# A change to a kernel

A Trainium2 kernel in raw Bass. Each change is traced through the code before it is run; then its result is given, and at the end why.

## The inputs

From the reference program:

~~~python
D_MODEL = 2048
BATCH = 1
SEQ = 256
DEPTH = 1
CHUNK = 64
N_MEM = 256
N_BRANCH = 3
D_CONV = D_MODEL // 2
CONV_WIDTH = 31
ATTN_HEAD_DIM = 64
D_ATTN = D_MODEL // 2
N_ATTN_HEADS = D_ATTN // ATTN_HEAD_DIM
LEFT_CHUNKS = 8
BAND = LEFT_CHUNKS + 1
MAX_REL = 256
N_MEM_HEADS = 4
D_MEM = D_MODEL // 2
MEM_HEAD_DIM = D_MEM // N_MEM_HEADS
D_FF = ((8 * D_MODEL // 3 + 255) // 256) * 256
FFN_CONV_WIDTH = 3
D_IN = 2 * D_CONV + 3 * D_ATTN + D_MEM + N_BRANCH * D_MODEL
SPLITS = (2 * D_CONV, 2 * D_CONV + 3 * D_ATTN, 2 * D_CONV + 3 * D_ATTN + D_MEM)
EPS = 1e-6
NEG_INF = -1e30
HEAD_DIM = 64
N_MIXERS = 4
HEADS_PER_MIXER = 8
GROUP_WIDTH = HEADS_PER_MIXER * HEAD_DIM
MIX_WIDTH = N_MIXERS * GROUP_WIDTH
N_HEADS_TOTAL = N_MIXERS * HEADS_PER_MIXER
SCALE = HEAD_DIM ** -0.5
REL_BUCKETS = 32
REL_MAX_DIST = 2048
DILATED_CONFIGS = ((128, 1), (512, 4), (2048, 16))
SWA_WINDOW = 128
SWA_KV_HEADS = 2
MOBA_BLOCK = 256
MOBA_TOPK = 3
NSA_KV_HEADS = 2
NSA_CMP_BLOCK = 32
def setup_inputs(seed=0):
    out = dict(first_inputs(seed))
    for name, value in second_inputs(seed + 1).items():
        if name != "x":
            out[name + "_2"] = value
    return out
def setup_inputs(seed=0):
    import zlib
    import numpy as np
    out = dict(_drawn_inputs(seed))
    spreads = {}
    factors = {'mem_norm_g': 7.987,
     'gate_b': 2.787,
     'conv_b': 2.804,
     'conv_ln_b': 5.496,
     'rel_bias': 4.691,
     'ffn_conv_b': 2.709,
     'norm1_g_2': 8.0,
     'norm2_g_2': 3.362,
     'nsa_pe_k_2': 8.0,
     'nsa_cmp_w1_k_2': 2.932,
     'nsa_cmp_w2_k_2': 2.779,
     'sinks_2': 64.0,
     'mix_norm_g_2': 8.0,
     'final_g_2': 7.968}
    for name, (base, spread) in spreads.items():
        noise = np.random.default_rng([zlib.crc32(name.encode()), seed]).standard_normal(out[name].shape)
        drawn = base * np.exp(spread * noise) if base else spread * noise
        out[name] = __import__('jax').numpy.asarray(drawn.astype(out[name].dtype))
    for name, factor in factors.items():
        out[name] = (out[name] * factor).astype(out[name].dtype)
    return out
~~~

## The kernel

This version passes the check below. Parts that the changes do not touch are left out, as marked.

~~~python
from contextlib import ExitStack, contextmanager
import numpy as np
import concourse.bass as bass
from concourse import mybir
F32 = mybir.dt.float32
F32R = mybir.dt.float32r
U32 = mybir.dt.uint32
ALU = mybir.AluOpType
ACT = mybir.ActivationFunctionType
AX = mybir.AxisListType
P = 128
S = 256
D = 2048
DC = D // P
HALF = D // 2
HC = HALF // P
TAPS = 31
PAD = TAPS - 1
DFF = 5632
FC = DFF // P
G1 = FC // 4
NE = 16
EPS = 1e-6
NEG = -1e30
NCMP = (S - 32) // 16 + 1
RAW = 2
SPL = 4
AHEAD = SPL - 1
POOLC = 75
PHASES = [("km", HC, "A"), ("vm", HC, "A"), ("qm", HC, "A"), ("q", HC, "A"), ("k", HC, "A"),
# ... lines 31 to 34 left out
def owners():
    own = ""
    for _, n, who in PHASES:
        if who:
            own += who * n
        else:
            own += "A" * 8 + "AAAADDDDAAAA" * (n // 12 - 1) + "DDDD"
    return own
OWN = owners()
NT = len(OWN)
BASE = {}
_at = 0
for _name, _n, _ in PHASES:
    BASE[_name] = _at
    _at += _n
PARAMS = [("mem_norm_g", 16), ("mix_norm_g", 16), ("ffn_norm_g", 16), ("final_norm_g", 16),
# ... lines 51 to 53 left out
PCOL = {}
# ... lines 55 to 58 left out
NPAR = _at
class Tile:
    def __init__(self, k, i=None, n=0, body=None):
        self.k, self.i, self.n, self.body = k, i, n, k if body is None else body
    def __add__(self, m):
        return Tile(self.k + m, self.i, self.n, self.body)
    def plus(self, value, slope):
        return value if self.i is None else value + slope * self.i
    def count(self):
        return self.plus(self.k + 1, self.n)
    def emptied(self, who):
        if self.i is None:
            return OWN[:max(self.k + 1, 0)].count(who)
        each = OWN[self.body:self.body + self.n].count(who)
        if each == 0:
            return OWN[:self.k + 1 + self.n].count(who)
        return OWN[:self.k + 1 + self.n].count(who) - each + each * self.i
class Tally:
    def __init__(self, sem):
        self.sem, self.n, self.i, self.per = sem, 0, None, 0
    def value(self):
        return self.n if self.i is None else self.n + self.per * self.i
    def add(self, ins):
        ins.then_inc(self.sem, 1)
        self.n += 1
        return self.value()
    @contextmanager
    def loop(self, i, per, rounds):
        self.i, self.per, began = i, per, self.n
        yield
        assert self.n - began == per, (self.n - began, per)
        self.i, self.n = None, began + per * rounds
def wait(eng, sem, value):
    if not isinstance(value, int) or value > 0:
        eng.wait_ge(sem, value)
KV_ORDER = [0, 4, 1, 5, 2, 6, 3, 7]
MEM_UNITS = [dict(kind="mem", q=2 * h, k=2 * h, v=2 * h) for h in range(4)]
LOCAL_UNITS = [dict(kind="local", q=h // 2, half=h % 2, k=h // 2, v=h // 2, head=h) for h in range(16)]
# ... lines 97 to 112 left out
SECOND_UNITS = second_units()
ALL_UNITS = MEM_UNITS + LOCAL_UNITS + SECOND_UNITS
def bias_dmas(unit):
    return {"mem": 0, "cmp": 0, "local": 4}.get(unit["kind"], 2)
def bias_total(u):
    return sum(bias_dmas(x) for x in ALL_UNITS[u % 2:u + 1:2])
NORMS = [("mem", 16), ("x", 16), ("lnmean", 8), ("lnvar", 8), ("ffn", 16), ("final", 16),
         ("norm1", 16), ("mixa", 4), ("mixb", 4), ("mixc", 4), ("mixd", 4), ("norm2", 16), ("final2", 16)]
NORM_AT = {n: k for k, (n, _) in enumerate(NORMS)}
# ... lines 122 to 129 left out
SPLITS = [("mem", 16), ("x", 16), ("oa", 8), ("om", 8), ("cv", 8), ("merged", 16), ("ffn", 16),
          ("norm1", 16), ("mixa", 4), ("mixb", 4), ("mixc", 4), ("mixd", 4), ("norm2", 16)]
SPLIT_AT, _at = {}, 0
for _name, _n in SPLITS:
    SPLIT_AT[_name] = (_at, _n)
    _at += _n
def split_end(name):
    return sum(SPLIT_AT[name])
ADA_STEPS = {2: 1, 3: 2, 4: 3, 5: 4, 8: 5, 9: 6, 10: 7, 11: 8}
def build(nc, tiles, ada_tiles, x_d, mem_d, params_d, rel_rev, onehot_d, maskrow_d, ident_d,
          cmpmask_d, tab_d, sinks_d, rbias_d, router_d, gd_d, w1_d, w2_d, pe_d, grp_d, out, fbias_d, comb_d):
    with ExitStack() as ctx:
        def sb(name, shape, dt=F32):
            return ctx.enter_context(nc.sbuf_tensor(name, shape, dt))
        def ps(name, shape):
            return ctx.enter_context(nc.psum_tensor(name, shape, F32))
        def sem(name):
            return ctx.enter_context(nc.semaphore(name))
# ... lines 148 to 164 left out
        cact = sb("cact", [P, DC])
# ... lines 166 to 173 left out
        emptied = {"A": sem("sums_emptied_act"), "D": sem("sums_emptied_dve")}
        L = {n: sem(f"loaded_{n}") for n in
             ("par", "mem", "x", "x_again", "ident", "tables", "sinks", "w1", "cmp", "gd", "router", "comb")}
        names = ["ones_set", "squares_ready", "sums_part", "variance_ready", "std_ready", "normed_ready",
                 "act_hi_ready", "act_lo_ready", "scores_ready", "max_ready", "exp_ready", "recip_ready",
                 "probs_ready", "probs_transposed", "probs_copied", "pv_ready", "head_out", "centered",
                 "conv_in", "conv_done", "dve_step", "merged_ready", "taps_done",
                 "silu_done", "pairs_read", "hidden_hi", "hidden_lo", "ada_used", "ada_summed",
                 "ada_sums", "ada_copied", "bias_rows", "bias_rows_copied",
                 "bias_rows_stored", "gd_hi", "gd_lo", "gd_sums", "gd_ready", "cmp_in", "cmp_hidden",
                 "cmp_gelu", "cmp_tanh", "cmp_out", "cmp_ready", "cv_silu", "router_hi",
                 "router_lo", "router_sums", "affinity", "combine", "combine_tr", "combine_copied",
                 "combine_stored", "y_ready", "output_stored", "final_ready", "masks_set", "c_act",
                 "first_out", "mean_sums", "cmp_sums", "cmp_out_used"]
        W = {n: sem(n) for n in names}
        bias_landed = [sem(f"bias_landed{i}") for i in range(2)]
        ada_landed = [sem(f"ada_landed{i}") for i in range(2)]
        def pc(name, j=None, n=1):
            at, width = PCOL[name]
            if j is None:
                return par[:, at:at + width]
            return par[:, at + j:at + j + n] if isinstance(j, int) else par[:, bass.ds(j + at, n)]
        def chunks(a, n):
            return pool[:, a:a + n, :]
        def flat(a, n):
            return pool[:, a:a + n, :].rearrange("p c s -> p (c s)")
        X, MEMX, KM, VM = 0, 16, 32, 40
        QM, Q, CV = 48, 56, 64
        K, V = 16, 24
        SQ = 64
        SQLN = 48
        GLU = 44
        B0, B1, B2 = 0, 16, 32
        H = 32
        ADA, ADACC = 0, 16
        US, YS, HF = 20, 25, 48
        PRE = 0
        Q2, K2, V2, W1, KP = 0, 16, 48, 64, 30
        SC1, SC2 = (0, 8, 12), (60, 28, 68)
        Y, COMB, ES = 0, 16, 52
        GDRAW, RRAW = 60, 60
        slots = flat(CV, 11)[:, 0:(HC + 1) * (S + PAD)].rearrange("p (c s) -> p c s", c=HC + 1)
        hp = slots[:, 1:HC + 1, :]
        cv = slots[:, 0:HC, 0:S]
        def one(name, src, c):
            return cv[:, c, :] if name in ("cv", "lnvar") else pool[:, src + c, :]
        us = flat(US, 5)[:, 0:4 * (S + 2)].rearrange("p (c s) -> p c s", c=4)
        _cols = [0]
        def col(n):
            _cols[0] += n
            return small[:, _cols[0] - n:_cols[0]]
# ... lines 225 to 237 left out
        def gate_col(part, qt, j):
            return gd[:, 24 * qt + j:24 * qt + j + 1]
# ... lines 240 to 242 left out
            def load_tile(t):
                wait(sp, lo_done, (t + -RAW).count())
                sp.dma_start(raw[:, t.k % RAW, :], tiles[t.k if t.i is None else t.i * t.n + t.k])\
                    .then_inc(landed[t.k % RAW], 16)
            def toeplitz(dst, dram, base, rows, cols, slot):
                sp.dma_start(dst, bass.AP(dram.tensor, base, [[dram.shape[2] - 1, rows], [1, cols]]))\
                    .then_inc(bias_landed[slot], 16)
# ... lines 250 to 264 left out
            def load_tiles(first, end):
                with sp.Fori(0, (end - first) // 4) as i:
                    for k in range(4):
                        load_tile(Tile(first + k, i, 4))
# ... lines 269 to 285 left out
        def _(act):
            def split(t):
                if t.i is None and t.k >= NT:
                    return
                wait(act, used, (t + -SPL).count())
                act.wait_ge(landed[t.k % RAW], t.plus(16 * (t.k // RAW + 1), 16 * (t.n // RAW)))
                nc.scalar.activation(w_hi[:, t.k % SPL, :], raw[:, t.k % RAW, :], ACT.Copy).then_inc(hi_done, 1)
            def sums(t, n=S):
                act.wait_ge(used, t.count())
                return psT[:, t.k % 2, 0:n]
            def linear(name, n, dest, scale):
                peeled = 4 if name == "km" else 0
                for k in range(peeled):
                    split(Tile(k + AHEAD))
                    nc.scalar.activation(pool[:, dest + k, :], sums(Tile(k)), ACT.Copy, scale=scale)\
                        .then_inc(emptied["A"], 1)
                with act.Fori(0, (n - peeled) // 4) as i:
                    for k in range(4):
                        t = Tile(BASE[name] + peeled + k, i, 4)
                        split(t + AHEAD)
                        nc.scalar.activation(pool[:, bass.ds(i * 4 + (dest + peeled + k), 1), :], sums(t), ACT.Copy,
                                             scale=scale).then_inc(emptied["A"], 1)
            def others(name, n):
                with act.Fori(0, n // 4) as i:
                    for k in range(4):
                        split(Tile(BASE[name] + k, i, 4) + AHEAD)
            def norm(name, src, sq=SQ):
                n = dict(NORMS)[name]
                for g in range(n // 4):
                    at = SQ_AT[name] + g
                    wait(act, W["sums_part"], at - 1)
                    nc.scalar.activation(chunks(sq + 4 * (at % 2), 4), (cv[:, 4 * g:4 * g + 4, :] if name == "lnvar" else chunks(src + 4 * g, 4)),
                                         ACT.Square).then_inc(W["squares_ready"], 1)
                act.wait_ge(W["variance_ready"], NORM_AT[name] + 1)
                nc.scalar.activation(var[:, :], var[:, :], ACT.Sqrt).then_inc(W["std_ready"], 1)
            def hi(name, src, dst, bias=None, pre=None):
                for c in range(SPLIT_AT[name][1]):
                    if pre:
                        act.wait_ge(W["normed_ready"], PRE_AT[pre] + c + 1)
                    nc.scalar.activation(a_hi[:, dst + c, :], one(name, src, c), ACT.Identity,
                                         bias=zero if bias is None else bias[:, c:c + 1])\
                        .then_inc(W["act_hi_ready"], 1)
# ... lines 328 to 379 left out
            with act.Fori(0, HC // 2) as i:
                for k in range(4):
# ... lines 382 to 385 left out
                    nc.scalar.activation(pool[:, GLU + k, :], sums(t), ACT.Copy if k % 2 else ACT.Sigmoid)\
                        .then_inc(emptied["A"], 1)
            act.wait_ge(W["head_out"], 20)
            act.wait_ge(W["conv_in"], 2 + HC)
            with act.Fori(0, 4) as i:
                for k in range(12):
                    t = Tile(BASE["gates"] + k, i, 12)
                    split(t + AHEAD)
                    nc.scalar.activation(pool[:, bass.ds(12 * i + k, 1), :], sums(t), ACT.Sigmoid,
                                         bias=pc("gate_b", 12 * i + k)).then_inc(emptied["A"], 1)
            hi("oa", Q, 8)
            hi("om", QM, 0)
# ... lines 398 to 401 left out
            for c in range(HC):
                act.wait_ge(W["normed_ready"], PRE_AT["lnvar"] + c + 1)
                nc.scalar.activation(cv[:, c, :], cv[:, c, :], ACT.Silu,
                                     bias=pc("ln_b", c)).then_inc(W["cv_silu"], 1)
            act.wait_ge(W["cv_silu"], HC)
            act.wait_ge(used, BASE["ym"])
# ... lines 408 to 411 left out
            hi("merged", B1, 0)
            others("wo", DC)
            act.wait_ge(emptied["D"], OWN[:BASE["ffn"]].count("D"))
            norm("ffn", H)
            act.wait_ge(used, BASE["ffn"])
            hi("ffn", PRE, 0, pre="ffn")
            def ffn_up(t, g, half, row):
                for k in range(4):
                    split(t + k + AHEAD)
                    f = 8 * g + (4 * half + k)
                    if k % 2 == 0:
                        act.wait_ge(W["pairs_read"], 4 * g + (2 * half + k // 2 + 1))
                    src = sums(t + k)
                    nc.scalar.activation(us[:, k, 2:2 + S], src, ACT.Copy)
                    nc.scalar.activation(pool[:, YS + k, :], src, ACT.Identity, scale=row("fconv_w", 2 * 88 + f),
                                         bias=row("fconv_b", f)).then_inc(emptied["A"], 1)
                    if k % 2:
                        act.wait_ge(W["taps_done"], 8 * g + (4 * half + k + 1))
                        nc.scalar.activation(pool[:, YS + k, :], pool[:, YS + k, :], ACT.Silu)\
                            .then_inc(W["silu_done"], 1)
            def expert_up(t, g, half, row):
                for k in range(4):
                    split(t + k + AHEAD)
                    if k % 2 == 0:
                        act.wait_ge(W["pairs_read"], 4 * g + (4 * G1 + 2 * half + k // 2 + 1))
                    nc.scalar.activation(pool[:, ES + k, :], sums(t + k), ACT.Copy if k % 2 else ACT.Silu)\
                        .then_inc(emptied["A"], 1)
            def hidden_hi(t, g, before):
                act.wait_ge(W["pairs_read"], 4 * g + (4 * before + 6))
                act.wait_ge(used, t.count())
                nc.scalar.activation(h_hi[:, :, :], chunks(HF, 4), ACT.Copy).then_inc(W["hidden_hi"], 1)
            def groups(name, up, n, before):
                b = BASE[name]
                for half in range(2):
                    up(Tile(b + 4 * half), 0, half, pc)
                hidden_hi(Tile(b + 7), 0, before)
                with act.Fori(0, n - 1) as i:
                    t = Tile(b + 8, i, 12)
                    up(t, i + 1, 0, pc)
                    for k in range(4):
                        split(t + 4 + k + AHEAD)
                    up(t + 8, i + 1, 1, pc)
                    hidden_hi(t + 11, i + 1, before)
                for k in range(4):
                    split(Tile(b + 12 * n - 4 + k) + AHEAD)
            act.wait_ge(L["par"], 16)
            nc.scalar.activation(cact[:, :], pc("c"), ACT.Silu).then_inc(W["c_act"], 1)
            groups("ffn", ffn_up, G1, 0)
            act.wait_ge(emptied["D"], OWN[:BASE["q2"]].count("D"))
            norm("final", H)
            act.wait_ge(W["normed_ready"], PRE_AT["norm1"])
            norm("norm1", H)
            act.wait_ge(used, BASE["q2"])
            hi("norm1", PRE, 0, bias=mod[:, 0:16], pre="norm1")
            linear("q2", 16, Q2, 1.0 / 8)
# ... lines 467 to 469 left out
            hflat = h_hi[:, :, :].rearrange("p c s -> p (c s)")
            nc.scalar.activation(hflat[:, 0:384], flat(GDRAW, 2)[:, 0:384], ACT.Copy).then_inc(W["gd_hi"], 1)
            for k in range(4):
                t = Tile(BASE["mixed2"] + k)
                split(t + AHEAD)
                nc.scalar.activation(pool[:, V2 + 8 + k, :], sums(t), ACT.Copy).then_inc(emptied["A"], 1)
            act.wait_ge(W["gd_sums"], 1)
            nc.scalar.activation(gd, psO[:, 0:48], ACT.Sigmoid).then_inc(W["gd_ready"], 1)
# ... lines 478 to 487 left out
            others("wout", DC)
            act.wait_ge(emptied["D"], OWN[:BASE["moe"]].count("D"))
            norm("norm2", H)
            act.wait_ge(used, BASE["moe"])
            hi("norm2", PRE, 0, bias=mod[:, 48:64], pre="norm2")
            act.wait_ge(L["router"], 16)
            nc.scalar.activation(hflat[:, 0:256], flat(RRAW, 1)[:, 0:256], ACT.Copy).then_inc(W["router_hi"], 1)
            act.wait_ge(W["router_sums"], 1)
            nc.scalar.activation(aff, psO[:, 0:32], ACT.Sigmoid).then_inc(W["affinity"], 1)
            act.wait_ge(W["combine_tr"], 1)
            nc.scalar.activation(pool[0:NE, RRAW + 2, :], psP[0:NE, 0:S], ACT.Copy).then_inc(W["combine_copied"], 1)
            groups("moe", expert_up, NE, G1)
            act.wait_ge(W["first_out"], DC)
            norm("final2", H)
        @block.tensor
        def _(pe):
            def begin(t):
                pe.wait_ge(lo_done, t.count())
                for who in "AD":
                    wait(pe, emptied[who], (t + -2).emptied(who))
            def three(ps_out, w, x_hi, x_lo, k, first, last):
                slot = w.k % SPL
                wh, wl = w_hi[:, slot, k * P:k * P + P], w_lo[:, slot, k * P:k * P + P]
                nc.tensor.matmul(ps_out, wh, x_hi, start=first, stop=False)
                nc.tensor.matmul(ps_out, wh, x_lo, start=False, stop=False)
                return nc.tensor.matmul(ps_out, wl, x_hi, start=False, stop=last)
            def feature_major(t):
                begin(t)
                for k in range(DC):
                    last = three(psT[:, t.k % 2, 0:S], t, a_hi[:, k, :], a_lo[:, k, :], k, k == 0, k == DC - 1)
                last.then_inc(used, 1)
            def token_major(t):
                begin(t)
                slot = t.k % SPL
                for tt in range(2):
                    dst = psT[:, t.k % 2, tt * P:tt * P + P]
                    for k in range(DC):
                        xh, xl = a_hi[:, k, tt * P:tt * P + P], a_lo[:, k, tt * P:tt * P + P]
                        wh, wl = w_hi[:, slot, k * P:k * P + P], w_lo[:, slot, k * P:k * P + P]
                        nc.tensor.matmul(dst, xh, wh, start=k == 0, stop=False)
                        nc.tensor.matmul(dst, xh, wl, start=False, stop=False)
                        last = nc.tensor.matmul(dst, xl, wh, start=False, stop=k == DC - 1)
                last.then_inc(used, 1)
            def half_width(t, a):
                begin(t)
                for n in range(2):
                    for k in range(HC):
                        last = three(psT[:, t.k % 2, n * S:n * S + S], t, a_hi[:, a + k, :], a_lo[:, a + k, :],
                                     HC * n + k, k == 0, k == HC - 1)
                last.then_inc(used, 1)
            def down(t):
                begin(t)
                for n in range(4):
                    for k in range(4):
                        last = three(psT[:, t.k % 2, n * S:n * S + S], t, h_hi[:, k, :], h_lo[:, k, :],
                                     4 * n + k, k == 0, k == 3)
                last.then_inc(used, 1)
            def tiles_of(name, n, multiply, *args):
                peeled = 4 if name in ("km", "ya") else 0
                for k in range(peeled):
                    multiply(Tile(BASE[name] + k), *args)
                with pe.Fori(0, (n - peeled) // 4) as i:
                    for k in range(4):
                        multiply(Tile(BASE[name] + peeled + k, i, 4), *args)
            def norm(name, sq=SQ):
                n = dict(NORMS)[name]
                wait(pe, W["variance_ready"], NORM_AT[name])
                for g in range(n // 4):
                    at = SQ_AT[name] + g
                    pe.wait_ge(W["squares_ready"], at + 1)
                    for c in range(4):
                        last = nc.tensor.matmul(psN, ones[:, :], pool[:, sq + 4 * (at % 2) + c, :],
                                                start=g == 0 and c == 0, stop=g == n // 4 - 1 and c == 3)
                    last.then_inc(W["sums_part"], 1)
            def outs_before(units, u):
                return sum(x.get("part") in (None, 2) for x in units[:u])
# ... lines 564 to 638 left out
            tiles_of("v", HC, token_major)
            pe.wait_ge(emptied["A"], BASE["glu"])
            attend(LOCAL_UNITS, 4, SC1, Q, K, V, 4)
            tiles_of("glu", 2 * HC, feature_major)
# ... lines 643 to 657 left out
            norm("ffn")
            pe.wait_ge(W["act_lo_ready"], split_end("ffn"))
            def ada_reduce(g):
                pe.wait_ge(W["ada_used"], 8 * g + 8)
                for m in range(8):
                    last = nc.tensor.matmul(psP[:, m:m + 1], flat(ADACC, 4)[:, m * P:m * P + P], ones[:, 0:1],
                                            start=True, stop=True)
                last.then_inc(W["ada_sums"], 1)
            def groups(name, n, before, ada):
                b = BASE[name]
                for k in range(8):
                    feature_major(Tile(b + k))
                with pe.Fori(0, n - 1) as i:
                    t = Tile(b + 8, i, 12)
                    for k in range(4):
                        feature_major(t + k)
                        if ada and k == 0:
                            ada_reduce(i)
                    pe.wait_ge(W["hidden_lo"], i + (before + 1))
                    for k in range(4):
                        down(t + 4 + k)
                    for k in range(4):
                        feature_major(t + 8 + k)
                if ada:
                    ada_reduce(n - 1)
                pe.wait_ge(W["hidden_lo"], before + n)
                for k in range(4):
                    down(Tile(b + 12 * n - 4 + k))
                if ada:
                    ada_reduce(n)
            groups("ffn", G1, 0, True)
            pe.wait_ge(L["tables"], 48)
            pe.wait_ge(W["ada_copied"], G1 + 1)
            nc.tensor.matmul(psP[0:32, :], flat(Q2, 1)[0:32, 0:32], flat(Q2 + 1, 2)[0:32, :], start=True, stop=True)\
                .then_inc(W["bias_rows"], 1)
            norm("final")
            norm("norm1")
            pe.wait_ge(W["act_lo_ready"], split_end("norm1"))
            tiles_of("q2", 16, feature_major)
            tiles_of("k2", 12, feature_major)
            tiles_of("v2", 8, token_major)
            feature_major(Tile(BASE["mixed2"]))
# ... lines 700 to 704 left out
            def narrow(n):
                for tt in range(2):
                    for k in range(DC):
                        xh, xl = a_hi[:, k, tt * P:tt * P + P], a_lo[:, k, tt * P:tt * P + P]
                        dst = psO[:, tt * n:tt * n + n]
                        nc.tensor.matmul(dst, xh, hh[:, k * n:k * n + n], start=k == 0, stop=False)
                        nc.tensor.matmul(dst, xh, hl[:, k * n:k * n + n], start=False, stop=False)
                        last = nc.tensor.matmul(dst, xl, hh[:, k * n:k * n + n], start=False, stop=k == DC - 1)
                return last
            pe.wait_ge(W["variance_ready"], NORM_AT["norm1"] + 1)
            narrow(24).then_inc(W["gd_sums"], 1)
            for r in range(2):
                pe.wait_ge(W["cmp_in"], r + 1)
                wait(pe, W["cmp_sums"], r)
                for part in range(2):
                    pe.wait_ge(L["w1"], 32 * (2 * r + part + 1))
                    for j in range(2):
                        for i in range(16):
# ... lines 723 to 756 left out
            groups("moe", NE, G1, False)
# ... lines 758 to 760 left out
        def _(dve):
            step = Tally(W["dve_step"])
            def link(ins):
                dve.wait_ge(step.sem, step.add(ins))
            def lo(t):
                if t.i is None and t.k >= NT:
                    return
                dve.wait_ge(hi_done, t.count())
                nc.vector.tensor_tensor(w_lo[:, t.k % SPL, :], raw[:, t.k % RAW, :],
                                        w_hi[:, t.k % SPL, :].bitcast(F32), ALU.subtract).then_inc(lo_done, 1)
            def others(name, n):
                with dve.Fori(0, n // 4) as i:
                    for k in range(4):
                        lo(Tile(BASE[name] + k, i, 4) + AHEAD)
            def root(name, width):
                m = NORM_AT[name]
                dve.wait_ge(W["sums_part"], SQ_AT[name] + dict(NORMS)[name] // 4)
                nc.vector.tensor_scalar(var[:, :], psN, 1.0 / width, EPS, ALU.mult, ALU.add)\
                    .then_inc(W["variance_ready"], 1)
                dve.wait_ge(W["std_ready"], m + (1 if m < NORM_AT["lnmean"] else 0))
                link(nc.vector.reciprocal(rstd[:, :], var[:, :]))
            def normed(name, src, dst, gain):
                for c in range(dict(NORMS)[name]):
                    nc.vector.scalar_tensor_tensor(one(name, dst, c), one(name, src, c), gain[:, c:c + 1],
                                                   rstd[:, :], ALU.mult, ALU.mult).then_inc(W["normed_ready"], 1)
            def act_lo(name, src, dst, bias=None):
                for c in range(SPLIT_AT[name][1]):
                    dve.wait_ge(W["act_hi_ready"], SPLIT_AT[name][0] + c + 1)
                    nc.vector.scalar_tensor_tensor(a_lo[:, dst + c, :], one(name, src, c),
                                                   zero if bias is None else bias[:, c:c + 1],
                                                   a_hi[:, dst + c, :].bitcast(F32), ALU.add, ALU.subtract)\
                        .then_inc(W["act_lo_ready"], 1)
# ... lines 793 to 920 left out
            def gated(name, gates, into):
                with dve.Fori(0, HC // 4) as i:
                    for k in range(4):
                        t = Tile(BASE[name] + k, i, 4)
                        lo(t + AHEAD)
                        dve.wait_ge(used, t.count())
                        g = pool[:, bass.ds(8 * i + (gates + 2 * k), 2), :].rearrange("p c s -> p (c s)")
                        nc.vector.tensor_tensor(g, psT[:, t.k % 2, 0:2 * S], g, ALU.mult).then_inc(emptied["D"], 1)
                        if into is not None:
                            m = pool[:, bass.ds(8 * i + (into + 2 * k), 2), :].rearrange("p c s -> p (c s)")
                            dve.wait_ge(emptied["D"], t.emptied("D"))
                            nc.vector.tensor_tensor(m, m, g, ALU.add).then_inc(W["merged_ready"], 1)
            gated("ya", B1, None)
            dve.wait_ge(emptied["D"], HC)
            act_lo("cv", CV, 8)
            gated("ym", B2, B1)
# ... lines 937 to 941 left out
            with dve.Fori(0, DC // 4) as i:
                for k in range(4):
                    t = Tile(BASE["wo"] + k, i, 4)
                    lo(t + AHEAD)
                    dve.wait_ge(used, t.count())
                    h = pool[:, bass.ds(4 * i + (H + k), 1), :]
                    nc.vector.tensor_tensor(h, psT[:, t.k % 2, 0:S], h, ALU.add).then_inc(emptied["D"], 1)
            dve.wait_ge(emptied["D"], OWN[:BASE["ffn"]].count("D"))
            root("ffn", D)
            normed("ffn", H, PRE, pc("ffn_norm_g"))
            act_lo("ffn", PRE, 0)
            nc.vector.memset(us[:, :, 0:2], 0.0).then_inc(W["pairs_read"], 2)
            def ada_tile(j, g):
                acc, src = flat(ADACC, 4), flat(ADA + 8 * (j % 2), 8)
                dve.wait_ge(ada_landed[j % 2], 64 * g + 16 * (j // 2 + 1))
                for r in range(2):
                    c, s = cact[:, 2 * j + r:2 * j + r + 1], src[:, 1024 * r:1024 * r + 1024]
                    if j == 0 and r == 0:
                        ins = nc.vector.tensor_scalar(acc, s, c, None, ALU.mult)
                    else:
                        ins = nc.vector.scalar_tensor_tensor(acc, s, c, acc, ALU.mult, ALU.add)
                    if r == 0:
                        link(ins)
                ins.then_inc(W["ada_used"], 1)
                dve.wait_ge(W["ada_used"], 8 * g + (j + 1))
            def ada_copy(g):
                dve.wait_ge(W["ada_sums"], g + 1)
                dst = mod[:, 8 * g:8 * g + 8] if isinstance(g, int) else mod[:, bass.ds(8 * g, 8)]
                nc.vector.tensor_copy(dst, psP[:, 0:8]).then_inc(W["ada_copied"], 1)
            def ffn_up(t, k, g, half):
                f = 8 * g + (4 * half + k)
                dve.wait_ge(emptied["A"], (t + k).emptied("A"))
                y = pool[:, YS + k, :]
                link(nc.vector.scalar_tensor_tensor(y, us[:, k, 1:1 + S], pc("fconv_w", 88 + f), y, ALU.mult, ALU.add))
                nc.vector.scalar_tensor_tensor(y, us[:, k, 0:S], pc("fconv_w", f), y, ALU.mult, ALU.add)\
                    .then_inc(W["taps_done"], 1)
                if k % 2:
                    dve.wait_ge(W["silu_done"], 4 * g + (2 * half + k // 2 + 1))
                    nc.vector.tensor_tensor(pool[:, HF + 2 * half + k // 2, :], y, pool[:, YS + k - 1, :], ALU.mult)\
                        .then_inc(W["pairs_read"], 1)
            def expert_up(t, k, g, half):
                if k % 2:
                    dve.wait_ge(emptied["A"], (t + k).emptied("A"))
                    h = pool[:, HF + 2 * half + k // 2, :]
                    w = pool[:, COMB + g, :] if isinstance(g, int) else pool[:, bass.ds(g + COMB, 1), :]
                    link(nc.vector.tensor_tensor(h, pool[:, ES + k - 1, :], pool[:, ES + k, :], ALU.mult))
                    nc.vector.tensor_tensor(h, h, w, ALU.mult).then_inc(W["pairs_read"], 1)
            def add_down(t, k, acc):
                dve.wait_ge(used, (t + k).count())
                a = flat(acc + 4 * k, 4)
                nc.vector.tensor_tensor(a, psT[:, (t + k).k % 2, :], a, ALU.add).then_inc(emptied["D"], 1)
            def hidden_lo(g):
                dve.wait_ge(W["hidden_hi"], g + 1)
                nc.vector.tensor_tensor(h_lo[:, :, :], chunks(HF, 4), h_hi[:, :, :].bitcast(F32), ALU.subtract)\
                    .then_inc(W["hidden_lo"], 1)
                dve.wait_ge(W["hidden_lo"], g + 1)
            def groups(name, up, n, before, acc, ada, links):
                b = BASE[name]
                for k in range(8):
                    lo(Tile(b + k) + AHEAD)
                    up(Tile(b + 4 * (k // 4)), k % 4, 0, k // 4)
                    if ada:
                        ada_tile(k, 0)
                hidden_lo(before)
                with dve.Fori(0, n - 1) as i:
                    with step.loop(i, links, n - 1):
                        t = Tile(b + 8, i, 12)
                        for k in range(12):
                            lo(t + k + AHEAD)
                            if 4 <= k < 8:
                                add_down(t + 4, k - 4, acc)
                            else:
                                up(t + 4 * (k // 4), k % 4, i + 1, k // 8)
                            if ada and k == 1:
                                ada_copy(i)
                            if ada and k in ADA_STEPS:
                                ada_tile(ADA_STEPS[k] - 1, i + 1)
                        hidden_lo(i + (before + 1))
                if ada:
                    ada_copy(n - 1)
                for k in range(4):
                    lo(Tile(b + 12 * n - 4 + k) + AHEAD)
                    add_down(Tile(b + 12 * n - 4), k, acc)
                    if ada:
                        for j in (2 * k, 2 * k + 1):
                            ada_tile(j, n)
                if ada:
                    ada_copy(n)
            dve.wait_ge(W["c_act"], 1)
            groups("ffn", ffn_up, G1, 0, H, True, 8 + 8)
            dve.wait_ge(W["ada_copied"], G1 + 1)
            link(nc.vector.tensor_tensor(mod[:, :], mod[:, :], pc("ada_b"), ALU.add))
            nc.vector.scalar_tensor_tensor(scale1[:, :], mod[:, 16:32], 1.0, pc("norm1_g"), ALU.add, ALU.mult)
            link(nc.vector.scalar_tensor_tensor(scale2[:, :], mod[:, 64:80], 1.0, pc("norm2_g"), ALU.add, ALU.mult))
            dve.wait_ge(W["bias_rows"], 1)
            nc.vector.tensor_tensor(flat(Q2 + 5, 2)[0:32, :], psP[0:32, :], flat(Q2 + 3, 2)[0:32, :], ALU.add)\
                .then_inc(W["bias_rows_copied"], 1)
            dve.wait_ge(emptied["D"], OWN[:BASE["q2"]].count("D"))
            root("final", D)
            normed("final", H, H, pc("final_norm_g"))
            root("norm1", D)
            dve.wait_ge(W["bias_rows_stored"], 16)
            normed("norm1", H, PRE, scale1)
            act_lo("norm1", PRE, 0, bias=mod[:, 0:16])
            others("q2", 16)
            others("k2", 12)
# ... lines 1048 to 1055 left out
            dve.wait_ge(L["cmp"], 80)
            dve.wait_ge(emptied["A"], OWN[:BASE["mixed2"] + 1].count("A"))
            for r in range(2):
                wait(dve, W["cmp_hidden"], 2 * r)
# ... lines 1060 to 1144 left out
            groups("moe", expert_up, NE, G1, Y, False, 4)
            dve.wait_ge(emptied["D"], OWN.count("D"))
            for c in range(DC):
                nc.vector.scalar_tensor_tensor(pool[:, H + c, :], pool[:, Y + c, :], mod[:, 80 + c:81 + c],
# ... lines 1149 to 1155 left out
        def _(pl):
            def attend(units, at, scratch):
                for u, unit in enumerate(units):
                    pl.wait_ge(W["recip_ready"], at + u + 1)
                    for qt in range(2):
                        w = {"mem": S, "cmp": NCMP}.get(unit["kind"], S if qt else P)
                        j = 2 * ((at + u) % 4) + qt
                        p = pool[:, scratch[0] + j, 0:w]
                        last = nc.gpsimd.tensor_scalar(p, p, rden[:, j:j + 1], 1.0, ALU.mult, ALU.mult)
                    last.then_inc(W["probs_ready"], 1)
            pl.dma_start(sinks, sinks_d.partition_broadcast(P)).then_inc(L["sinks"], 16)
            pl.dma_start(rb, rbias_d.partition_broadcast(P)).then_inc(L["sinks"], 16)
            pl.dma_start(grp, grp_d[:, 0:NE]).then_inc(L["sinks"], 16)
            pl.dma_start(iota, grp_d[:, NE:2 * NE]).then_inc(L["sinks"], 16)
            pl.dma_start(cm_add, cmpmask_d[:, 0:2 * NCMP]).then_inc(L["sinks"], 16)
            pl.dma_start(cm_mul, cmpmask_d[:, 2 * NCMP:4 * NCMP]).then_inc(L["sinks"], 16)
# ... lines 1172 to 1179 left out
            pl.dma_start(chunks(H, DC), x_d).then_inc(L["x_again"], 16)
            pl.wait_ge(W["act_lo_ready"], split_end("merged"))
            pl.dma_start(flat(GDRAW, 2)[:, 0:384], gd_d).then_inc(L["gd"], 16)
            pl.wait_ge(W["act_lo_ready"], split_end("ffn"))
            for s in range(2):
                pl.dma_start(flat(ADA + 8 * s, 8), ada_tiles[s]).then_inc(ada_landed[s], 16)
            with pl.Fori(0, 4 * (G1 + 1) - 1) as i:
                for s in range(2):
                    pl.wait_ge(W["ada_used"], 2 * i + (s + 1))
                    pl.dma_start(flat(ADA + 8 * s, 8), ada_tiles[2 * i + (2 + s)]).then_inc(ada_landed[s], 16)
            pl.wait_ge(W["ada_used"], 8 * (G1 + 1))
            pl.dma_start(flat(Q2, 1)[0:32, 0:32], tab_d).then_inc(L["tables"], 16)
            pl.dma_start(flat(Q2 + 1, 2)[0:32, :], onehot_d).then_inc(L["tables"], 16)
            pl.dma_start(flat(Q2 + 3, 2)[0:32, :], maskrow_d).then_inc(L["tables"], 16)
            pl.wait_ge(W["hidden_lo"], G1)
            pl.dma_start(flat(28, 1)[:, 0:64], w2_d[0]).then_inc(L["cmp"], 16)
            pl.dma_start(flat(28, 1)[:, 64:P], w2_d[0]).then_inc(L["cmp"], 16)
# ... lines 1197 to 1210 left out
            pl.wait_ge(W["act_lo_ready"], split_end("norm2"))
            nc.gpsimd.memset(chunks(Y, DC), 0.0).then_inc(W["y_ready"], 1)
            pl.wait_ge(W["combine_copied"], 1)
            pl.dma_start(comb_d, pool[0:NE, RRAW + 2, :]).then_inc(W["combine_stored"], 16)
            pl.wait_ge(W["combine_stored"], 16)
            pl.dma_start(chunks(COMB, NE), comb_d.partition_broadcast(P)).then_inc(L["comb"], 16)
            pl.wait_ge(L["comb"], 16)
SMALL_LOADS = 6
INPUTS = ["tiles", "ada_tiles", "x", "mem", "params", "rel_rev", "onehot", "maskrow", "ident", "cmpmask",
          "tab", "sinks", "rbias", "router", "gd", "w1", "w2", "pe", "grp"]
def bucket(dist):
    dist = np.maximum(dist, 0)
    large = 16 + (np.log(np.maximum(dist, 1).astype(np.float32) / np.float32(16))
                  / np.float32(np.log(2048 / 16)) * np.float32(16)).astype(np.int32)
    return np.where(dist < 16, dist, np.minimum(large, 31))
def constants():
# ... lines 1227 to 1236 left out
    grp = np.tile(np.concatenate([np.arange(NE) // 4, np.arange(NE)]), (P, 1))
    return dict(onehot=onehot, maskrow=maskrow, ident=np.eye(P, dtype=np.float32),
                cmpmask=cmpmask.astype(np.float32), grp=grp.astype(np.float32))
def layout(a):
    def chunk_cols(v):
        return v.reshape(-1, P).T
    def fm(x):
        return np.ascontiguousarray(x.T.reshape(-1, P, x.shape[0]).transpose(1, 0, 2))
    def cut(w, kc, nc_):
        k, n = w.shape
        t = w.reshape(k // (kc * P), kc, P, n // (nc_ * P), nc_, P)
        return t.transpose(3, 0, 2, 4, 1, 5).reshape(-1, P, 2048)
    def down(w):
        k, n = w.shape
        t = w.reshape(k // 512, 4, P, n // 512, 4, P)
        return t.transpose(0, 3, 2, 4, 1, 5).reshape(-1, P, 2048)
    def pairs(a_, b_):
        return np.stack([a_, b_], axis=1).reshape(-1, P, 2048)
    def grouped(up, dn):
        n = len(dn) // 4
        up, dn = up.reshape(n, 8, P, 2048), dn.reshape(n, 4, P, 2048)
        parts = [up[0]]
        for g in range(1, n):
            parts += [up[g, 0:4], dn[g - 1], up[g, 4:8]]
        return parts + [dn[n - 1]]
# ... lines 1262 to 1266 left out
    up = cut(a["w_up"][0], 16, 1)
    two = a["w_in_2"][0]
    o = np.cumsum([0, 512, 512, 512, 512, 128, 128, 512, 512, 512, 512, 128, 128, 128, 128, 128, 128, 24])
    part = [two[:, o[n]:o[n + 1]] for n in range(17)]
    def heads(w):
        return w.reshape(D, 8, 64)[:, KV_ORDER].reshape(D, 512)
    def rows(w):
        w = w.reshape(4, 8, 64, -1).copy()
        for m in (1, 3):
            w[m] = w[m][KV_ORDER]
        return w.reshape(D, -1)
# ... lines 1278 to 1289 left out
    ada = a["ada_w_2"][0].reshape(8, 2, P, 12, 1024)
    out["ada_tiles"] = ada.transpose(3, 0, 2, 1, 4).reshape(96, P, 2048)
# ... lines 1292 to 1294 left out
        final_norm_g=a["final_norm_g"], norm1_g=a["norm1_g_2"], norm2_g=a["norm2_g_2"],
# ... lines 1296 to 1300 left out
    out["rel_rev"] = np.tile(a["rel_bias"][0][:, None, ::-1], (1, 64, 1))
# ... lines 1302 to 1306 left out
    def w1(w):
        return w[0].reshape(2, 16, 64, P).transpose(0, 2, 1, 3).reshape(2, 64, 2048)
# ... lines 1309 to 1313 left out
def kernel(**inputs):
# ... lines 1315 to 1319 left out
    for name in INPUTS:
        arrays[name + "_dram"] = np.ascontiguousarray(laid[name])
        args.append(nc.dram_tensor(name + "_dram", laid[name].shape, F32, kind="ExternalInput").ap())
    out = nc.dram_tensor("out_dram", (P, DC, S), F32, kind="ExternalOutput").ap()
    fbias = nc.dram_tensor("bias_rows_dram", (32, P, 512), F32, kind="Internal").ap()
    comb = nc.dram_tensor("combine_dram", (NE, S), F32, kind="Internal").ap()
# ... lines 1326 to 1330 left out
~~~

## The check

Each version is built for the chip and then run in the instruction-level simulator with its race detector on. The run must end, and the outputs must be finite and agree with the reference within bounds. A version can fail by a data race, a semaphore race, a deadlock, NaN or inf, wrong values, a read of memory that it has not written, or a refusal by the build. The simulator fills memory that was never written with NaN and refuses most reads of bytes that still belong to an earlier tile.

## Change 1, to the kernel above

~~~diff
--- before.py
+++ after.py
@@ -135,7 +135,6 @@
     _at += _n
 def split_end(name):
     return sum(SPLIT_AT[name])
-ADA_STEPS = {2: 1, 3: 2, 4: 3, 5: 4, 8: 5, 9: 6, 10: 7, 11: 8}
 def build(nc, tiles, ada_tiles, x_d, mem_d, params_d, rel_rev, onehot_d, maskrow_d, ident_d,
           cmpmask_d, tab_d, sinks_d, rbias_d, router_d, gd_d, w1_d, w2_d, pe_d, grp_d, out, fbias_d, comb_d):
     with ExitStack() as ctx:
@@ -178,7 +177,7 @@
                  "act_hi_ready", "act_lo_ready", "scores_ready", "max_ready", "exp_ready", "recip_ready",
                  "probs_ready", "probs_transposed", "probs_copied", "pv_ready", "head_out", "centered",
                  "conv_in", "conv_done", "dve_step", "merged_ready", "taps_done",
-                 "silu_done", "pairs_read", "hidden_hi", "hidden_lo", "ada_used", "ada_summed",
+                 "silu_done", "pairs_read", "hidden_hi", "hidden_lo", "ada_used", "ada_added", "ada_summed",
                  "ada_sums", "ada_copied", "bias_rows", "bias_rows_copied",
                  "bias_rows_stored", "gd_hi", "gd_lo", "gd_sums", "gd_ready", "cmp_in", "cmp_hidden",
                  "cmp_gelu", "cmp_tanh", "cmp_out", "cmp_ready", "cv_silu", "router_hi",
@@ -683,14 +682,13 @@
                 pe.wait_ge(W["hidden_lo"], before + n)
                 for k in range(4):
                     down(Tile(b + 12 * n - 4 + k))
-                if ada:
-                    ada_reduce(n)
             groups("ffn", G1, 0, True)
+            norm("final")
+            ada_reduce(G1)
             pe.wait_ge(L["tables"], 48)
             pe.wait_ge(W["ada_copied"], G1 + 1)
             nc.tensor.matmul(psP[0:32, :], flat(Q2, 1)[0:32, 0:32], flat(Q2 + 1, 2)[0:32, :], start=True, stop=True)\
                 .then_inc(W["bias_rows"], 1)
-            norm("final")
             norm("norm1")
             pe.wait_ge(W["act_lo_ready"], split_end("norm1"))
             tiles_of("q2", 16, feature_major)
@@ -951,19 +949,6 @@
             normed("ffn", H, PRE, pc("ffn_norm_g"))
             act_lo("ffn", PRE, 0)
             nc.vector.memset(us[:, :, 0:2], 0.0).then_inc(W["pairs_read"], 2)
-            def ada_tile(j, g):
-                acc, src = flat(ADACC, 4), flat(ADA + 8 * (j % 2), 8)
-                dve.wait_ge(ada_landed[j % 2], 64 * g + 16 * (j // 2 + 1))
-                for r in range(2):
-                    c, s = cact[:, 2 * j + r:2 * j + r + 1], src[:, 1024 * r:1024 * r + 1024]
-                    if j == 0 and r == 0:
-                        ins = nc.vector.tensor_scalar(acc, s, c, None, ALU.mult)
-                    else:
-                        ins = nc.vector.scalar_tensor_tensor(acc, s, c, acc, ALU.mult, ALU.add)
-                    if r == 0:
-                        link(ins)
-                ins.then_inc(W["ada_used"], 1)
-                dve.wait_ge(W["ada_used"], 8 * g + (j + 1))
             def ada_copy(g):
                 dve.wait_ge(W["ada_sums"], g + 1)
                 dst = mod[:, 8 * g:8 * g + 8] if isinstance(g, int) else mod[:, bass.ds(8 * g, 8)]
@@ -1000,8 +985,6 @@
                 for k in range(8):
                     lo(Tile(b + k) + AHEAD)
                     up(Tile(b + 4 * (k // 4)), k % 4, 0, k // 4)
-                    if ada:
-                        ada_tile(k, 0)
                 hidden_lo(before)
                 with dve.Fori(0, n - 1) as i:
                     with step.loop(i, links, n - 1):
@@ -1014,21 +997,18 @@
                                 up(t + 4 * (k // 4), k % 4, i + 1, k // 8)
                             if ada and k == 1:
                                 ada_copy(i)
-                            if ada and k in ADA_STEPS:
-                                ada_tile(ADA_STEPS[k] - 1, i + 1)
                         hidden_lo(i + (before + 1))
                 if ada:
                     ada_copy(n - 1)
                 for k in range(4):
                     lo(Tile(b + 12 * n - 4 + k) + AHEAD)
                     add_down(Tile(b + 12 * n - 4), k, acc)
-                    if ada:
-                        for j in (2 * k, 2 * k + 1):
-                            ada_tile(j, n)
-                if ada:
-                    ada_copy(n)
             dve.wait_ge(W["c_act"], 1)
-            groups("ffn", ffn_up, G1, 0, H, True, 8 + 8)
+            groups("ffn", ffn_up, G1, 0, H, True, 8)
+            dve.wait_ge(emptied["D"], OWN[:BASE["q2"]].count("D"))
+            root("final", D)
+            normed("final", H, H, pc("final_norm_g"))
+            ada_copy(G1)
             dve.wait_ge(W["ada_copied"], G1 + 1)
             link(nc.vector.tensor_tensor(mod[:, :], mod[:, :], pc("ada_b"), ALU.add))
             nc.vector.scalar_tensor_tensor(scale1[:, :], mod[:, 16:32], 1.0, pc("norm1_g"), ALU.add, ALU.mult)
@@ -1036,9 +1016,6 @@
             dve.wait_ge(W["bias_rows"], 1)
             nc.vector.tensor_tensor(flat(Q2 + 5, 2)[0:32, :], psP[0:32, :], flat(Q2 + 3, 2)[0:32, :], ALU.add)\
                 .then_inc(W["bias_rows_copied"], 1)
-            dve.wait_ge(emptied["D"], OWN[:BASE["q2"]].count("D"))
-            root("final", D)
-            normed("final", H, H, pc("final_norm_g"))
             root("norm1", D)
             dve.wait_ge(W["bias_rows_stored"], 16)
             normed("norm1", H, PRE, scale1)
@@ -1183,10 +1160,33 @@
             pl.wait_ge(W["act_lo_ready"], split_end("ffn"))
             for s in range(2):
                 pl.dma_start(flat(ADA + 8 * s, 8), ada_tiles[s]).then_inc(ada_landed[s], 16)
-            with pl.Fori(0, 4 * (G1 + 1) - 1) as i:
-                for s in range(2):
-                    pl.wait_ge(W["ada_used"], 2 * i + (s + 1))
-                    pl.dma_start(flat(ADA + 8 * s, 8), ada_tiles[2 * i + (2 + s)]).then_inc(ada_landed[s], 16)
+            pl.wait_ge(W["c_act"], 1)
+            added = Tally(W["ada_added"])
+            def ada_group(g, loads):
+                acc = flat(ADACC, 4)
+                for j in range(8):
+                    src = flat(ADA + 8 * (j % 2), 8)
+                    pl.wait_ge(ada_landed[j % 2], 64 * g + 16 * (j // 2 + 1))
+                    for r in range(2):
+                        c, s = cact[:, 2 * j + r:2 * j + r + 1], src[:, 1024 * r:1024 * r + 1024]
+                        if j == 0 and r == 0:
+                            if not isinstance(g, int) or g > 0:
+                                pl.wait_ge(W["ada_sums"], g)
+                            ins = nc.gpsimd.tensor_scalar(acc, s, c, 1.0, ALU.mult, ALU.mult)
+                        else:
+                            ins = nc.gpsimd.scalar_tensor_tensor(acc, s, c, acc, ALU.mult, ALU.add)
+                        if r == 0:
+                            pl.wait_ge(added.sem, added.add(ins))
+                    ins.then_inc(W["ada_used"], 1)
+                    pl.wait_ge(W["ada_used"], 8 * g + (j + 1))
+                    if j + 2 < 8 or loads:
+                        pl.dma_start(flat(ADA + 8 * (j % 2), 8), ada_tiles[8 * g + (j + 2)])\
+                            .then_inc(ada_landed[j % 2], 16)
+            ada_group(0, True)
+            with pl.Fori(0, G1 - 1) as i:
+                with added.loop(i, 8, G1 - 1):
+                    ada_group(i + 1, True)
+            ada_group(G1, False)
             pl.wait_ge(W["ada_used"], 8 * (G1 + 1))
             pl.dma_start(flat(Q2, 1)[0:32, 0:32], tab_d).then_inc(L["tables"], 16)
             pl.dma_start(flat(Q2 + 1, 2)[0:32, :], onehot_d).then_inc(L["tables"], 16)
~~~

### Trace

1. Hunks in order.
 - `ADA_STEPS` is deleted and a semaphore `ada_added` is added.
 - PE: `ada_reduce(n)` leaves `groups`. `norm("final")` now runs before `ada_reduce(G1)` and the bias-row matmul (psN, psP, `ada_sums`).
 - DVE: `ada_tile` and its three call sites go. The link count falls from `8 + 8` to `8`. The final-norm block moves ahead of `ada_copy(G1)`.
 - Pool: the plain load loop becomes `ada_group`, with arithmetic on chunks 0 to 15 (sources), 16 to 19 (accumulator) and `cact`. It uses `ada_landed`, `ada_added`, `ada_used` and `ada_sums`.

2. Tile indices and landing counts. G1 is 44 // 4 = 11, so there are 12 groups and 96 tiles. Tiles 0 and 1 are loaded up front. Group g, step j issues tile 8g+j+2 into slot j % 2.
 - Group 0, j=0 loads tile 2, and j=7 loads tile 9, which is group 1's j=1.
 - The loop covers groups 1 to 10, and group 10, j=7 loads tile 89.
 - Group 11 has `loads` False and stops at j=5, tile 93+2 = 95. All 96 are loaded, none out of range.
 - Tile 8g+j is number 4g + j//2 + 1 on its slot, so the wait `64 * g + 16 * (j // 2 + 1)` is exact: 16 at the start, 64·5+16·3 = 368 for group 5 j=4, and 704+64 = 768 at the end. Each slot has only one load in flight, since the next is issued after `pl.wait_ge(W["ada_used"], 8 * g + (j + 1))`.

3. Tallies. `added.add` runs once per j, at r == 0, so 8 per group. Group 0 gives 1 to 8. In the loop the value is 9+8i up to 16+8i: 9..16 for i=0, 49..56 for i=5, 81..88 for i=9. The assertion `began == per` difference is 8. After it, `n` is 8+80 = 88, and group 11 gives 89..96. On DVE, each `ffn_up` has one `link`, and an iteration makes eight calls (k = 0..3, 8..11), so 8 matches the new argument.

4. Pool's own read-after-write. r=0 writes `acc`, then Pool waits on `ada_added`. r=1 reads it, increments `ada_used`, and Pool waits again before the next j. Both reads of the source are complete before the refill DMA. The Trainium skill's GPSIMD page warns that consecutive Pool instructions are no barrier between cores; here a completion wait follows every one.

5. Can Pool overwrite `acc` while PE reads it? Group g starts with `pl.wait_ge(W["ada_sums"], g)`. Group 1 waits for 1, which `ada_reduce(0)` gives. Group 6 waits for 6. Group 11 waits for 11, given by `ada_reduce(n - 1)`, the eleventh. PE in turn waits for `8 * g + 8` before reading. Closed both ways.

6. Can PE overwrite psP before DVE has copied it? Formerly DVE raised `ada_used` itself after the copy, and now Pool does. PE's `ada_reduce(i+1)` has no wait on `ada_copied`.
 - It follows `feature_major` of tile b+8+12(i+1), whose `begin` waits for `lo_done` of that tile.
 - DVE issues that `lo` at k=9 of iteration i (9+3 = 12), while `ada_copy(i)` is at k=1. The VectorE queue is strict FIFO by the skill's PSUM page, with a drain between instructions by its Vector page. That page warns that the drain does not make a same-engine read-after-write safe; this is a source read retired before another engine's overwrite.
 - The intervening `link` waits and the `hidden_lo` wait belong to later iterations' points too: `link` at k=2 waits on an increment raised after the copy. So the copy's order before `lo_done` rests on in-order DVE completion, as did the old copy before `ada_used`.
 - `ada_reduce(10)` comes after `feature_major(t + 8 + k)` of i=9, whose `lo` is at k=5 or later. It is behind copy 9.
 - `ada_reduce(11)` follows `norm("final")`, which waits for squares. ACT made those only after `emptied["D"]` reached the count before q2, raised by the last `add_down`, after `ada_copy(n - 1)`. Closed.

7. What else did the removed DVE waits order? Candidates are H, HF, US and YS.
 - `add_down` rereads H one iteration later; `dve.wait_ge(W["hidden_lo"], g + 1)` stands between.
 - HF is read by `hidden_lo` after `hidden_hi`, which waits `pairs_read` 4g+6.
 - In `ffn_up`, the second tap follows a `link`, and the product waits on `silu_done`, itself behind `taps_done`.
 - ACT refills US and YS after `pairs_read`. None used the ada waits.

8. First use of memory by Pool. Chunks 16 to 19 held merged data (B1). Pool waits for `split_end("ffn")`, which lies behind the wo tiles and every split of merged. `cact` is written by ACT, and Pool waits `c_act` 1. US begins at chunk 20 and the accumulator ends at 19, so there is no overlap. PE reads `acc` last in `ada_reduce(G1)`, before k2 can write there. Table loads into chunks 0 to 4 wait `ada_used` 96.

9. Deadlock at the tail. PE needs squares, ACT needs `emptied["D"]`, and DVE gives that with its last `add_down`, without any need of group 11. DVE `root("final")` needs PE's norm, which now comes first. PE then waits `ada_used` 96, and Pool needs only `ada_sums` 11. DVE's `ada_copy(G1)` waits for 12, then `ada_copied` is 12, PE writes the bias rows, and DVE goes on to `root("norm1")`. PE's `norm("norm1")` follows. The old order on DVE paired with the old order on PE, and both moved together. Inside the loop, PE waits on Pool and Pool only on the earlier reduce. `c_act` comes from ACT before its `groups`. No cycle.

10. Final norm placement. `normed("final", H, H, ...)` works in place on H; norm1's squares wait for `normed_ready`, and `root("norm1")` waits `sums_part`, so DVE's reread of H is ordered. `mod` is added to only after `ada_copied` 12, covering all 96 columns. Squares use chunks 64 to 71, clear of the ada buffers. The Pool lines 1197 to 1210 are left out; the wait on `bias_rows_copied` may come there, and its producer still runs. Where psN and psP are placed is left out too.

11. Operand legality. `nc.gpsimd.tensor_scalar` with a `[P, 1]` pointer and 1.0 has the form already in Pool's `attend`. `nc.gpsimd.scalar_tensor_tensor` is new on Pool. Operands are fp32 SBUF, all starting at partition 0, with no PSUM. The Trainium skill bars Pool from PSUM only, and does not say whether this opcode is accepted there. This remains open and is the chief doubt. In value, 1.0 as second factor changes nothing.

12. Weighing. Counts, slots, accumulator reuse and tail order close. The riskiest new access is Pool's overwrite of `acc` against PE's read, closed by `pl.wait_ge(W["ada_sums"], g)`, with the psP reuse next, closed by `lo_done` and `squares_ready`. The remaining risk is a build refusal of `scalar_tensor_tensor` on Pool. A pass is forecast.

Verdict before the run: it passes the check (chance of passing: 71 in 100).

### Result

The version was refused by the build.

~~~text
ValueError: I-15810: Engine Pool is invalid for TensorScalarPtr instruction. Must be DVE. A scalar_tensor_tensor runs only on the Vector engine (DVE), and the compiler refuses the program. Use nc.vector.scalar_tensor_tensor
  line 1326, in kernel: build(nc, *args, out, fbias, comb)
  line 1132, in build: @block.gpsimd
  line 1185, in _: ada_group(0, True)
  line 1177, in ada_group: ins = nc.gpsimd.scalar_tensor_tensor(acc, s, c, acc, ALU.mult, ALU.add)
~~~

## Trying a fix

Step 11 named this open doubt. The message's TensorScalarPtr is the `nc.gpsimd.scalar_tensor_tensor` at line 1177, reached from `ada_group(0, True)`; the message allows it only on DVE. Pool needs a scaled source, a completion wait and a `tensor_tensor` add, with the tally's loop count raised to match.

~~~diff
--- before.py
+++ after.py
@@ -1175,5 +1175,7 @@
                             ins = nc.gpsimd.tensor_scalar(acc, s, c, 1.0, ALU.mult, ALU.mult)
                         else:
-                            ins = nc.gpsimd.scalar_tensor_tensor(acc, s, c, acc, ALU.mult, ALU.add)
+                            scaled = nc.gpsimd.tensor_scalar(s, s, c, 1.0, ALU.mult, ALU.mult)
+                            pl.wait_ge(added.sem, added.add(scaled))
+                            ins = nc.gpsimd.tensor_tensor(acc, acc, s, ALU.add)
                         if r == 0:
                             pl.wait_ge(added.sem, added.add(ins))
@@ -1185,5 +1187,5 @@
             ada_group(0, True)
             with pl.Fori(0, G1 - 1) as i:
-                with added.loop(i, 8, G1 - 1):
+                with added.loop(i, 23, G1 - 1):
                     ada_group(i + 1, True)
             ada_group(G1, False)
~~~

The product is formed in place in the landed source, as `attend` does with `p`, and the add follows its completion wait. Each group has 16 halves, 15 of them scaled, so `ada_added` rises by 8 + 15 = 23, ending at 276. The refill still waits on `ada_used`, after every source access. No memory is added. What remains is the psP reuse and the moved tail order, which a refused build never ran; a pass is likely. Chance of passing: 83 in 100.

The patched version passed the check.

The run confirms that the build accepts Pool's `tensor_scalar` in place and `tensor_tensor`, and that the count of 23 and the moved tail order pass together; the patched version was not run on a chip. The patch cures the fault for the check, and the multiply-add stays on Pool. It gives up the fused instruction: 15 halves of each group now take two Pool instructions with a wait between them. No other printed place needs mending.

## Why change 1 failed

The deciding rule, that a `scalar_tensor_tensor` runs only on the Vector engine, comes from the build's message. It is a rule of the opcode, so no wait or count could have avoided the refusal. Before the change the same multiply-add stood in `ada_tile` as `nc.vector.scalar_tensor_tensor`, on the allowed engine.

On a chip. The build refuses this version, so no program exists and nothing reaches a chip.

The trace in hindsight. Step 11 reached the very call, noting that it "is new on Pool", and left it open. Step 12 named a build refusal of this opcode as the remaining risk, yet still forecast a pass. The false step was to weigh the lack of a known bar as likely acceptance. Step 11's claim of a bar "from PSUM only" was also too wide: a plain DMA transpose, for one, cannot be issued from Pool either.

The printed kernel gave a warning, not a proof: every printed `scalar_tensor_tensor` stood on `nc.vector`, and the only printed compute on Pool was `tensor_scalar` and `memset`. The precedent from `attend` covered `tensor_scalar` alone. The rule itself had to be known.

Step 6 has a muddled remark: the `link` at k=2 lies in the same iteration as `ada_copy(i)`, not a later one. Its `lo` of tile b+20+12i does fall at k=9. The waits on `ada_landed`, `ada_sums` and `ada_used` and the tail order, traced in steps 2, 5, 6 and 9, are kept in the patched version, which passed. The `ada_added` tally of step 3 holds for the failing version; the patched one needs 23 per group.

To carry over. When a change moves arithmetic from the Vector engine to Pool, check each opcode for Pool support by itself before tracing semaphores. A printed Pool `tensor_scalar` does not vouch for `scalar_tensor_tensor`.
